# A change to a kernel

A Trainium2 kernel in raw Bass. Each change is traced through the code before it is run; then its result is given, and at the end why.

## The inputs

From the reference program:

~~~python
D_MODEL = 1024
BATCH = 1
SEQ = 512
DEPTH = 1
D_MIX = D_MODEL
D_POOL = D_MIX // 2
POOL_WINDOWS = (2, 4, 8, 16)
N_POOL_GROUPS = len(POOL_WINDOWS)
POOL_GROUP = D_POOL // N_POOL_GROUPS
D_SSM = D_MIX - D_POOL
SSM_GROUP = 16
N_SSM_GROUPS = D_SSM // SSM_GROUP
SSM_STATE = 64
N_DIR = 2
DT_MIN = 0.001
DT_MAX = 0.1
N_EXPERT_GROUPS = 4
EXPERTS_PER_GROUP = 8
TOP_K_IN_GROUP = 2
D_EXPERT = D_MODEL // 4
D_PLE = 256
RMS_EPS = 1e-6
kernel_name = 'hymba_pool_s5_hmoe_block'
F32 = jnp.float32
~~~

The reference program's inputs, by name, type and shape:

~~~text
x: float32 [1, 512, 1024]
p: float32 [1, 1, 512, 256]
g_mix: float32 [1, 1024]
w_in: float32 [1, 1024, 1024]
pool_w: float32 [1, 4, 128, 128]
pool_scale: float32 [1, 512]
ssm_a_re: float32 [1, 2, 32, 64]
ssm_a_im: float32 [1, 2, 32, 64]
ssm_log_dt: float32 [1, 2, 32]
ssm_b_re: float32 [1, 2, 32, 64, 16]
ssm_b_im: float32 [1, 2, 32, 64, 16]
ssm_c_re: float32 [1, 2, 32, 16, 64]
ssm_c_im: float32 [1, 2, 32, 16, 64]
ssm_d: float32 [1, 512]
glu_w: float32 [1, 512, 512]
glu_b: float32 [1, 512]
w_out: float32 [1, 1024, 1024]
g_ffn: float32 [1, 1024]
router_grp_w: float32 [1, 1024, 4]
router_grp_b: float32 [1, 4]
router_exp_w: float32 [1, 4, 1024, 8]
router_exp_b: float32 [1, 4, 8]
exp_w_gate: float32 [1, 4, 8, 1024, 256]
exp_w_up: float32 [1, 4, 8, 1024, 256]
exp_w_down: float32 [1, 4, 8, 256, 1024]
g_ple: float32 [1, 1024]
ple_gate_w: float32 [1, 1024, 1024]
ple_gate_b: float32 [1, 1024]
ple_proj_w: float32 [1, 256, 1024]
g_final: float32 [1024]
~~~

## The kernel

This version passes the check below. Parts that the changes do not touch are left out, as marked.

~~~python
from contextlib import ExitStack
import concourse.bass as bass
import numpy as np
from concourse import mybir
ALU = mybir.AluOpType
ACT = mybir.ActivationFunctionType
AX = mybir.AxisListType
F32 = mybir.dt.float32
I32 = mybir.dt.int32
P = 128
T = 512
DM = 1024
NT = T // P
KC = DM // P
DP = 512
WINDOWS = (2, 4, 8, 16)
PAD = 8
PW_ = T + 2 * PAD
G = 32
CH = 16
NS = 64
L = 8
NCH = T // L
GB = 8
NB = G // GB
# ... lines 26 to 28 left out
DE = 256
DPLE = 256
EPS = 1e-6
CAP = 64
ROUNDS = T // CAP
PIECE = 2048
NPIECE = 18
# ... lines 36 to 59 left out
    half = (np.arange(P) // CAP).astype(np.float32)[:, None]
# ... lines 61 to 63 left out
C_ID, C_TRI, C_ONE, C_EDGE, C_NUM, C_LOW, C_PAIR, C_HALF, C_PLACE, C_END = (
    0, 128, 256, 384, 448, 480, 488, 496, 497, 625)
def at(t, parts, off, dims):
    p0, p1 = parts
    width = t.shape[1]
    return bass.AP(t, p0 * width + off, [[width, p1 - p0]] + [list(d) for d in dims])
def dr(a, off, dims):
    return bass.AP(a.tensor, off, [list(d) for d in dims])
def least(eng, sem, value):
    if isinstance(value, int) and value <= 0:
        return
    eng.wait_ge(sem, value)
class Chain:
    def __init__(self, eng, sem):
        self.eng, self.sem, self.n = eng, sem, 0
    def do(self, ins):
        ins.then_inc(self.sem, 1)
        self.n += 1
        return self.n
    def settle(self):
        self.eng.wait_ge(self.sem, self.n)
def build(nc, A, out):
    ctx = ExitStack()
    with ctx:
        def sb(name, width, dt=F32):
            return ctx.enter_context(nc.sbuf_tensor(name, [P, width], dt))
        def sem(name):
            return ctx.enter_context(nc.semaphore(name))
        def scratch(name, shape, dt=F32):
            return nc.dram_tensor(name, shape, dt, kind="Internal").ap()
        ALL = (0, P)
        FWD, BWD = (0, NS), (NS, P)
        ring = sb("ring", 12 * PIECE)
        h = sb("h", NT * DM)
        big = sb("big", KC * DM)
        ut = sb("ut", KC * T)
        moe = sb("moe", 6144)
        zbuf = sb("zbuf", NB * T + 4 * PW_)
        cst = sb("cst", C_END)
        rw = sb("rw", KC * (NG + NE))
        vec = sb("vec", 24 + 12)
        small = sb("small", 64 + 8 * G)
# ... lines 106 to 116 left out
        vrow = sb("vrow", P)
        bank = [ctx.enter_context(nc.psum_tensor(f"bank{k}", [P, 512], F32)) for k in range(8)]
        V_MIX, V_FFN, V_PLE, V_POOL, V_D, V_GLU = 0, 8, 16, 24, 28, 32
        S_SS, S_RS, S_EPS, S_W1, S_W2, S_SS2, S_RS2, S_SS3, S_RS3, S_SS4, S_RS4, S_WARM = (
            0, 4, 8, 12, 16, 20, 24, 28, 32, 36, 40, 44)
        S_A2, S_T1, S_T2 = 64, 64 + 4 * G, 64 + 6 * G
        R_CW, R_CWN = 0, 4608
        R_U = 9216
        R_BB, R_BBI = R_U + 2048, R_U + 2048 + 528
        R_CL = R_BB + 1056
        R_W = R_CL + 1024
# ... lines 128 to 144 stand in the diff
        XG = ((moe, M_XG), (moe, M_XG + DM), (ut, 2 * DM), (ut, 3 * DM))
        Z_SSM, Z_POOL = 0, NB * T
        Q = {}
        q = 0
        for name, n in (("gm", NT), ("d4", NT * 4), ("e4", NT * 4), ("gs", NT), ("gp", NT),
# ... lines 150 to 154 left out
                        ("pa", 2 * NT * 32), ("pb", 2 * NT * 32), ("r1", NT), ("r2", NT), ("e1", NT), ("e2", NT), ("mx", 1)):
            Q[name] = q
# ... lines 157 to 163 stand in the diff
        pairs_d = scratch("pairs_d", [4 * T, DM // 2])
        ld_c, ld_small, ld_vec, ld_win0, ld_win1, ld_b, ld_craw, ld_poolw = (
            sem(n) for n in ("ld_c", "ld_small", "ld_vec", "ld_win0", "ld_win1", "ld_b", "ld_craw", "ld_poolw"))
        ld_x = [sem(f"ld_x{t}") for t in range(NT)]
        ld_wout0, ld_wout1, ld_glu, ld_ppw, ld_wple, ld_fin = (
            sem(n) for n in ("ld_wout0", "ld_wout1", "ld_glu", "ld_ppw", "ld_wple", "ld_fin"))
        gu_ready = [sem(f"gu_ready{k}") for k in range(NPIECE // 3)]
        down_ready = [sem(f"down_ready{k}") for k in range(NPIECE // 3)]
        dve_step, pool_step = sem("dve_step"), sem("pool_step")
# ... lines 173 to 193 stand in the diff
        d4_done, df_done, ex_done, mask_done, rank_ps, place_done, tbl_ps, slot_done, tbl_filled, tbl_set, idx_done = (
            sem(n) for n in ("d4_done", "df_done", "ex_done", "mask_done", "rank_ps", "place_done", "tbl_ps", "slot_done",
# ... lines 196 to 205 left out
        comb, r_done, gate_ps, gate_in, gate_sb, gated, fin_done = (
            sem(n) for n in ("comb", "r_done", "gate_ps", "gate_in", "gate_sb", "gated", "fin_done"))
        stored = sem("stored")
        ident = at(cst, ALL, C_ID, [[1, P]])
# ... lines 210 to 219 stand in the diff
        def place(p):
# ... lines 221 to 223 left out
        E_WPLE, E_PPW, E_PIN, E_PPT = 6 * PIECE, 10 * PIECE, 11 * PIECE, 11 * PIECE + NT * DPLE
# ... lines 225 to 232 left out
        def vcol(c):
            return at(vec, ALL, c, [[1, 1]])
# ... lines 235 to 242 left out
        def weights(eng, p):
            slot = p % NPIECE // 3
            load_piece(eng, p // 3, p % 3, place(p), gu_ready[slot] if p % 3 < 2 else down_ready[slot])
        @block.sync
        def _(sp):
# ... lines 248 to 276 stand in the diff
            sp.dma_start(at(moe, ALL, M_PW, [[P, 4], [1, P]]),
                         dr(A["pool_w"], 0, [[P, P], [P * P, 4], [1, P]])).then_inc(ld_poolw, 16)
# ... lines 279 to 288 left out
            for m in range(NB):
                sp.wait_ge(zs_done, m + 1)
                for g in range(GB):
                    sp.dma_start(dr(z_d, (m * GB + g) * NCH, [[G * NCH, CH], [CH * G * NCH, L], [1, NCH]]),
                                 at(zbuf, (CH * g, CH * g + CH), Z_SSM + m * T, [[NCH, L], [1, NCH]])
                                 ).then_inc(zs_stored, 16)
# ... lines 295 to 334 stand in the diff
                weights(sp, p)
# ... lines 336 to 383 left out
        def _(act):
            def copy(o, i, signal):
# ... lines 386 to 398 stand in the diff
                act.wait_ge(ss_done, t + 1)
                act.activation(at(small, ALL, S_RS + t, [[1, 1]]), at(small, ALL, S_SS + t, [[1, 1]]), ACT.Sqrt,
                               bias=at(small, ALL, S_EPS, [[1, 1]]), scale=1.0 / DM).then_inc(rms_root, 1)
            act.wait_ge(ld_small, 64)
            act.activation(at(ring, (0, G), R_LAM + 2 * P + 2, [[1, 2]]), at(ring, (0, G), R_LAM + 2 * P, [[1, 2]]),
# ... lines 404 to 419 stand in the diff
                     at(bank[m % 2], ALL, 0, [[L, NCH], [1, L]]), zs_done)
# ... lines 421 to 432 left out
            def wt_out(b):
                for hb in range(2):
# ... lines 435 to 437 left out
                    for ri in range(2):
                        copy(at(moe, ALL, M_WT + (b % 2) * 2048 + ri * 1024 + hb * 512, [[1, 512]]),
# ... lines 440 to 520 stand in the diff
                act.activation(at(moe, (0, CAP), M_SG, [[1, DE]]), at(bank[1 + e % 2], (0, CAP), 0, [[1, DE]]),
                               ACT.Silu).then_inc(sg_sb, 1)
# ... lines 523 to 576 left out
        def _(dve):
            own = Chain(dve, dve_step)
            def tt(o, a, b, op):
                return dve.tensor_tensor(o, a, b, op)
            def seq(ins):
                own.do(ins)
                own.settle()
# ... lines 584 to 606 left out
            seq(dve.scalar_tensor_tensor(lam(5), lam(6), -TP2, lam(5), ALU.mult, ALU.add))
# ... lines 608 to 614 stand in the diff
            seq(tt(lam(10), are, are, ALU.mult))
# ... lines 616 to 631 left out
            seq(tt(lam(6), lam(6), lam(7), ALU.subtract))
# ... lines 633 to 640 stand in the diff
                by = lo + n - 1
# ... lines 642 to 661 left out
            own.do(dve.tensor_copy(at(small, ALL, S_A2 + 2 * G, [[1, G]]), grid(pi + 8 * G, [[1, G]])))
# ... lines 663 to 679 stand in the diff
                    if b:
                        dve.wait_ge(wt_ps, 2 * b + hb - 1)
                    g0 = b * GB + hb * 4
                    gsc = [[P, 4], [CH, L], [1, CH]]
# ... lines 684 to 695 left out
                    own.settle()
# ... lines 697 to 710 stand in the diff
                tt(t2, a_im2, grid(prev, [[G, 2], [1, G]]), ALU.mult).then_inc(scan_a, 1)
                dve.wait_ge(scan_a, n * 3 + 1)
                tt(grid(new, [[1, 2 * G]]), grid(new, [[1, 2 * G]]), at(lanes, ALL, PS_T1, [[1, 2 * G]]),
                   ALU.add).then_inc(scan_a, 1)
                dve.wait_ge(scan_a, n * 3 + 3)
# ... lines 716 to 736 stand in the diff
                   at(ring, ALL, R_YC + m * T, [[NCH, L], [1, NCH]]), ALU.mult).then_inc(cat_done, 1)
# ... lines 738 to 950 left out
        def _(pool):
            own = Chain(pool, pool_step)
            def seq(ins):
                own.do(ins)
                own.settle()
# ... lines 956 to 960 left out
            for off in (0, PAD + T):
# ... lines 962 to 967 stand in the diff
                own.settle()
                seq(pool.tensor_copy(at(ring, FWD, pc, [[1, 9 * G]]), at(ring, FWD, pw, [[1, 9 * G]])))
# ... lines 970 to 996 stand in the diff
                while n < w:
                    width = PW_ - 2 * n + 1
                    dst = M_PT + k * PW_
# ... lines 1000 to 1008 left out
                                              ALU.mult))
# ... lines 1010 to 1016 stand in the diff
                pool.tensor_tensor(hv, hv, at(moe, ALL, M_PT + (n % 2) * 512, [[1, 512]]), ALU.add
# ... lines 1018 to 1091 left out
        def _(pe):
            def mm(o, a, b, start, stop, loose=False):
                return pe.matmul(o, a, b, start=start, stop=stop, skip_group_check=loose)
# ... lines 1095 to 1103 stand in the diff
                pe.wait_ge(xn_done, t + 1)
                for j in range(KC):
                    last = pe.transpose(bank[j][:, t * P:(t + 1) * P], at(moe, ALL, M_XN + t * DM + j * P, [[1, P]]),
# ... lines 1107 to 1111 left out
            pe.wait_ge(lam_done, 1)
            for k, src in enumerate((12, 13, 14, 15)):
# ... lines 1114 to 1120 stand in the diff
            pe.transpose(bank[6][:, 0:12], at(vrow, (0, 12), 0, [[1, P]]), at(cst, (0, 12), C_ID, [[1, 12]])
                         ).then_inc(c_ps, 1)
# ... lines 1123 to 1135 stand in the diff
                least(pe, e_done, 4 * b)
                for ri in range(2):
                    for g in range(GB):
                        last = mm(bank[B_E + ri][:, g * NCH:(g + 1) * NCH],
                                  at(moe, ALL, M_WT + (b % 2) * 2048 + ri * 1024 + g * P, [[1, P]]),
                                  rv(R_U + (b * GB + g) * NCH, NCH), True, True)
                last.then_inc(e_ps, 1)
            def w_rows(b):
                for hb in range(2):
                    pe.wait_ge(w_built, 2 * b + hb + 1)
                    least(pe, wt_done, 2 * (2 * b + hb))
                    for ri in range(2):
                        for g in range(4 * hb, 4 * hb + 4):
                            last = pe.transpose(bank[B_WT + ri][:, (g % 4) * P:(g % 4 + 1) * P],
# ... lines 1150 to 1190 stand in the diff
                for c in chunks:
                    if n == 0 and c >= 4:
                        pe.wait_ge(cat_done, c - 3)
                    last = mm(bank[dst][:, :], at(ut, ALL, c * T + t * P, [[1, P]]),
                              at(big, ALL, c * DM + half * 512, [[1, 512]]), c == chunks[0], c == chunks[-1])
                return last
            def wout0(n):
                least(pe, wo0_sb, n - 2)
# ... lines 1199 to 1241 stand in the diff
                for j in range(KC):
                    last = pe.transpose(bank[2 * t + j // 4][:, (j % 4) * P:(j % 4 + 1) * P],
# ... lines 1244 to 1394 left out
~~~

## The check

Each version is built for the chip and then run in the instruction-level simulator with its race detector on. The run must end, and the outputs must be finite and agree with the reference within bounds. A version can fail by a data race, a semaphore race, a deadlock, NaN or inf, wrong values, a read of memory that it has not written, or a refusal by the build. The simulator fills memory that was never written with NaN and refuses most reads of bytes that still belong to an earlier tile.

## Change 1, to the kernel above

~~~diff
--- before.py
+++ after.py
@@ -128,17 +128,19 @@
         R_T = R_W + 2048
         R_X = R_T + 4096
         R_CRAW = R_CW
+        R_K = R_W
         R_PW = R_T
         R_PC = R_PW + 18 * G
-        R_COEF = R_PC + 18 * G
-        R_TMP = R_COEF + 2 * G
+        R_CS, R_CD = R_PC + 27 * G, R_PC + 27 * G + 512
+        R_TMP = R_CD + 512
         R_GLU = R_T
         R_Y = R_U
         R_YC = R_X
         R_ZG = R_X + 2048
         R_LAM = R_X
         R_BRAW = R_X + 2560
-        assert R_TMP + 2 * 1152 <= R_X and R_X + 65 * 64 <= 12 * PIECE
+        assert R_TMP + 1152 <= R_X and R_X + 65 * 64 <= 12 * PIECE
+        B_KB, KB = 0, 48
         M_WT, M_XO, M_XN = 0, 0, 0
         M_PT, M_PW = 4096, 4096 + 2 * PW_
         M_XT, M_HG, M_SG, M_HT, M_XG = 0, 2048, 2176, 2432, 4096
@@ -157,7 +159,6 @@
             q += n
         assert q <= 4096
         z_d = scratch("z_d", [P, G * NCH])
-        y_d = scratch("y_d", [P, G * NCH])
         k_d = scratch("k_d", [G * CH, 15 * CH])
         v_d = scratch("v_d", [T, DM])
         tbl_d = scratch("tbl_d", [T * NE, 1], I32)
@@ -173,21 +174,21 @@
         ss_done, rms_root, rstd_done, turned_ps, ut_done = (
             sem(n) for n in ("ss_done", "rms_root", "rstd_done", "turned_ps", "ut_done"))
         xn_done, vec_done = sem("xn_done"), sem("vec_done")
-        c_ps, c_done, lam_dt, lam_arg, lam_exp, lam_red, lam_sin, lam_done, lam_ps, lam_lane = (
+        c_ps, c_done, lam_dt, lam_arg, lam_exp, lam_red, lam_sin, lam_done, lam_ps = (
             sem(n) for n in ("c_ps", "c_done", "lam_dt", "lam_arg", "lam_exp", "lam_red", "lam_sin",
-                             "lam_done", "lam_ps", "lam_lane"))
+                             "lam_done", "lam_ps"))
+        ld_gain, kb_done = sem("ld_gain"), sem("kb_done")
         pow_done, pin_done = sem("pow_done"), sem("pin_done")
         win_ps, zs_done, zs_stored = sem("win_ps"), sem("zs_done"), sem("zs_stored")
         u_ready = [sem(f"u_ready{m}") for m in range(NB)]
-        yc_ready = [sem(f"yc_ready{m}") for m in range(NB)]
         w_built, wt_ps, wt_done, e_ps, e_done = (
             sem(n) for n in ("w_built", "wt_ps", "wt_done", "e_ps", "e_done"))
         cw_built, k_ps, k_done, k_stored, toep_ready, tu_done = (
             sem(n) for n in ("cw_built", "k_ps", "k_done", "k_stored", "toep_ready", "tu_done"))
         zp_ps, zp_done, diff_done, a_ps, a_done, wo0_ps, wo0_sb, wo0_done = (
             sem(n) for n in ("zp_ps", "zp_done", "diff_done", "a_ps", "a_done", "wo0_ps", "wo0_sb", "wo0_done"))
-        scan_a, scan_b, xo_re, xo_im, y_ps, y_sb, y_stored = (
-            sem(n) for n in ("scan_a", "scan_b", "xo_re", "xo_im", "y_ps", "y_sb", "y_stored"))
+        scan_a, scan_b, xo_fwd, xo_bwd, y_ps, y_even, y_odd, yt_ps = (
+            sem(n) for n in ("scan_a", "scan_b", "xo_fwd", "xo_bwd", "y_ps", "y_even", "y_odd", "yt_ps"))
         yd_done, zg_done, glu_ps, gate_done, cat_done, wo1_ps, h_done = (
             sem(n) for n in ("yd_done", "zg_done", "glu_ps", "gate_done", "cat_done", "wo1_ps", "h_done"))
         v_done, v_stored, log_ps, logit_sb = sem("v_done"), sem("v_stored"), sem("log_ps"), sem("logit_sb")
@@ -210,10 +211,14 @@
         ident32 = at(cst, (0, 32), C_ID, [[1, 32]])
         B_PIN, B_TMP, B_WT, B_E = 2, 3, 4, 6
         PS_A2, PS_T1, PS_T2 = 0, 4 * G, 6 * G
-        K_FWD, K_BWD, K_MID = 0, 1, 2
+        K_BANK = (4, 5, 6, 7, 2, 0)
         Y_BANK, A_BANK = (0, 1, 2, 4), (5, 6, 7)
-        def k_place(hh, dst):
-            return (4 + 2 * hh, 0) if dst == K_FWD else (5 + 2 * hh, 0) if dst == K_BWD else (4 + 2 * hh, 448)
+        YT_BANK, G_BANK = (3, 0, 5, 1), (2, 4, 7, 6)
+        XO_CUT = (0, 12, 24, 36, 48, 58, NCH)
+        ZP_ORDER, M_ORDER = (3, 2, 1, 0), (0, 2, 1, 3)
+        def y_split(b):
+            return (at(ring, ALL, R_Y + b // 2 * 2 * T + b % 2 * 4 * CH, [[CH, 4], [P, L], [1, CH]]),
+                    at(bank[Y_BANK[b]], ALL, 0, [[P, 4], [CH, L], [1, CH]]))
         PP_BANK = (0, 2, 6, 7)
         ROOT3 = tuple(NT + t + 1 for t in range(NT))
         ROOT4 = tuple(2 * NT + t + 1 for t in range(NT))
@@ -248,29 +253,24 @@
             sp.dma_start(cst[:, :], A["consts"]).then_inc(ld_c, 16)
             for t in range(NT):
                 sp.dma_start(at(h, ALL, t * DM, [[1, DM]]), x_d[t * P:(t + 1) * P, :]).then_inc(ld_x[t], 16)
-            for n, name in enumerate(("ssm_a_re", "ssm_a_im")):
-                sp.dma_start(at(ring, (0, G), R_LAM + n * P, [[NS, 2], [1, NS]]),
-                             dr(A[name], 0, [[NS, G], [G * NS, 2], [1, NS]])).then_inc(ld_small, 16)
-            for d in range(2):
-                sp.dma_start(at(ring, (0, G), R_LAM + 2 * P + d, [[1, 1]]),
-                             dr(A["ssm_log_dt"], d * G, [[1, G], [1, 1]])).then_inc(ld_small, 16)
             sp.dma_start(at(big, ALL, 0, [[DP, KC], [1, DP]]),
                          dr(A["w_in"], DP, [[KC * DM, P], [DM, KC], [1, DP]])).then_inc(ld_win0, 16)
-            for n, name in enumerate(("g_mix", "g_ffn", "g_ple")):
-                sp.dma_start(at(vec, ALL, 8 * n, [[1, KC]]), dr(A[name], 0, [[KC, P], [1, KC]])).then_inc(ld_vec, 16)
-            for n, name in enumerate(("pool_scale", "ssm_d", "glu_b")):
-                sp.dma_start(at(vrow, (4 * n, 4 * n + 4), 0, [[1, P]]),
-                             dr(A[name], 0, [[P, 4], [1, P]])).then_inc(ld_vec, 16)
+            for n, name in enumerate(("ssm_b_re", "ssm_b_im")):
+                for d in range(2):
+                    sp.dma_start(at(ring, (d * NS, d * NS + NS), R_BRAW + n * G * CH, [[CH, G], [1, CH]]),
+                                 dr(A[name], d * G * NS * CH, [[CH, NS], [NS * CH, G], [1, CH]])
+                                 ).then_inc(ld_b, 16)
             for n, name in enumerate(("ssm_c_re", "ssm_c_im")):
                 for d in range(2):
                     sp.dma_start(at(ring, ALL, R_CRAW + n * 4 * P + d * NS, [[P, NB], [1, NS]]),
                                  dr(A[name], d * G * CH * NS, [[NS, P], [GB * CH * NS, NB], [1, NS]])
                                  ).then_inc(ld_craw, 16)
-            for n, name in enumerate(("ssm_b_re", "ssm_b_im")):
-                for d in range(2):
-                    sp.dma_start(at(ring, (d * NS, d * NS + NS), R_BRAW + n * G * CH, [[CH, G], [1, CH]]),
-                                 dr(A[name], d * G * NS * CH, [[CH, NS], [NS * CH, G], [1, CH]])
-                                 ).then_inc(ld_b, 16)
+            for n, name in enumerate(("pool_scale", "ssm_d", "glu_b")):
+                sp.dma_start(at(vrow, (4 * n, 4 * n + 4), 0, [[1, P]]),
+                             dr(A[name], 0, [[P, 4], [1, P]])).then_inc(ld_vec, 16)
+            for n, name in enumerate(("g_ffn", "g_ple")):
+                sp.dma_start(at(vec, ALL, 8 + 8 * n, [[1, KC]]), dr(A[name], 0, [[KC, P], [1, KC]])
+                             ).then_inc(ld_vec, 16)
             sp.dma_start(at(big, ALL, KC * DP, [[DP, KC], [1, DP]]),
                          dr(A["w_in"], 0, [[KC * DM, P], [DM, KC], [1, DP]])).then_inc(ld_win1, 16)
             sp.wait_ge(turned_ps, 1)
@@ -295,40 +295,34 @@
                 sp.wait_ge(zs_stored, 16 * GB * (m + 1))
                 sp.dma_start(at(ring, ALL, R_U + m * T, [[1, T]]),
                              dr(z_d, m * T, [[G * NCH, P], [1, T]])).then_inc(u_ready[m], 16)
-            sp.wait_ge(win_ps, NB)
+            sp.wait_ge(zp_ps, NB)
+            sp.dma_start(at(big, ALL, 4 * DM, [[DM, 4], [1, DM]]),
+                         dr(A["w_out"], 4 * P * DM, [[DM, P], [P * DM, 4], [1, DM]])).then_inc(ld_wout1, 16)
+            sp.wait_ge(k_ps, 6)
             sp.dma_start(at(big, ALL, 0, [[DM, 4], [1, DM]]),
                          dr(A["w_out"], 0, [[DM, P], [P * DM, 4], [1, DM]])).then_inc(ld_wout0, 16)
+            sp.wait_ge(k_done, 6)
             for hh in range(2):
-                sp.wait_ge(k_done, 3 * (hh + 1))
-                for q in range(4):
-                    sp.dma_start(dr(k_d, (hh * 16 + q) * CH * 15 * CH,
-                                    [[15 * CH, CH], [4 * CH * 15 * CH, 4], [1, 15 * CH]]),
-                                 at(ring, (32 * q, 32 * q + CH), R_W + hh * 960, [[240, 4], [1, 240]])
+                for row, slot, lag, n in ((0, 1, 8, 7), (CH, 2, 0, 7), (2 * CH, 0, 7, 1)):
+                    p0 = hh * NS + row
+                    sp.dma_start(dr(k_d, hh * 16 * CH * 15 * CH + lag * CH,
+                                    [[15 * CH, CH], [CH * 15 * CH, 16], [1, n * CH]]),
+                                 at(ring, (p0, p0 + CH), R_K + slot * CH, [[9 * CH, 16], [1, n * CH]])
                                  ).then_inc(k_stored, 16)
-            sp.wait_ge(k_stored, 16 * 8)
+            sp.wait_ge(k_stored, 16 * 6)
             sp.wait_ge(cw_built, NB)
             for s in range(L):
                 sp.dma_start(at(ring, (CH * s, CH * s + CH), R_T, [[P, G], [1, P]]),
                              dr(k_d, (L - 1 - s) * CH, [[15 * CH, CH], [CH * 15 * CH, G], [1, P]])
                              ).then_inc(toep_ready, 16)
-            sp.wait_ge(zp_ps, NB)
-            sp.dma_start(at(big, ALL, 4 * DM, [[DM, 4], [1, DM]]),
-                         dr(A["w_out"], 4 * P * DM, [[DM, P], [P * DM, 4], [1, DM]])).then_inc(ld_wout1, 16)
             sp.wait_ge(tu_done, 1)
             sp.dma_start(at(ring, ALL, R_GLU, [[DP, 4], [1, DP]]),
                          dr(A["glu_w"], 0, [[DP, P], [P * DP, 4], [1, DP]])).then_inc(ld_glu, 16)
-            sp.wait_ge(xo_re, 4)
-            sp.wait_ge(xo_im, 4)
-            for m in range(NB):
-                sp.wait_ge(y_sb, m + 1)
-                sp.dma_start(dr(y_d, m * T, [[G * NCH, P], [1, T]]),
-                             at(ring, ALL, R_Y + m * T, [[1, T]])).then_inc(y_stored, 16)
-                sp.wait_ge(y_stored, 16 * (m + 1))
-                for g in range(GB):
-                    sp.dma_start(at(ring, (CH * g, CH * g + CH), R_YC + m * T, [[NCH, L], [1, NCH]]),
-                                 dr(y_d, (m * GB + g) * NCH, [[G * NCH, CH], [CH * G * NCH, L], [1, NCH]])
-                                 ).then_inc(yc_ready[m], 16)
-            for p in range(6):
+            sp.wait_ge(y_ps, NB)
+            for p in range(4):
+                weights(sp, p)
+            sp.wait_ge(yt_ps, NB)
+            for p in range(4, 6):
                 weights(sp, p)
             sp.wait_ge(cat_done, NB)
             for p in range(6, 12):
@@ -386,13 +380,20 @@
                 act.activation(o, i, ACT.Copy).then_inc(signal, 1)
             def mean_root(src, junk, ss, t, done):
                 act.activation(junk, src, ACT.Square, accum_out=at(small, ALL, ss + t, [[1, 1]])).then_inc(done, 1)
-            def warm(k):
-                act.activation(at(small, ALL, S_WARM + k, [[1, 1]]), at(small, ALL, S_EPS, [[1, 1]]), ACT.Sqrt)
+            def warm(k, function=ACT.Sqrt):
+                act.activation(at(small, ALL, S_WARM + k, [[1, 1]]), at(small, ALL, S_EPS, [[1, 1]]), function)
             def take(j, gain):
                 act.activation(at(ut, ALL, j * T, [[1, T]]), bank[j][:, :], ACT.Copy, scale=vcol(gain + j)
                                ).then_inc(ut_done, 1)
+            act.dma_start(at(vec, ALL, V_MIX, [[1, KC]]), dr(A["g_mix"], 0, [[KC, P], [1, KC]])).then_inc(ld_gain, 16)
+            for n, name in enumerate(("ssm_a_re", "ssm_a_im")):
+                act.dma_start(at(ring, (0, G), R_LAM + n * P, [[NS, 2], [1, NS]]),
+                              dr(A[name], 0, [[NS, G], [G * NS, 2], [1, NS]])).then_inc(ld_small, 16)
+            for d in range(2):
+                act.dma_start(at(ring, (0, G), R_LAM + 2 * P + d, [[1, 1]]),
+                              dr(A["ssm_log_dt"], d * G, [[1, G], [1, 1]])).then_inc(ld_small, 16)
             act.wait_ge(eps_set, 1)
-            warm(0)
+            warm(0, ACT.Sqrt)
             for t in range(NT):
                 act.wait_ge(ld_x[t], 16)
                 mean_root(at(h, ALL, t * DM, [[1, DM]]), at(moe, ALL, M_XN + t * DM, [[1, DM]]), S_SS, t, ss_done)
@@ -404,16 +405,14 @@
                            ACT.Exp).then_inc(lam_dt, 1)
             act.wait_ge(lam_arg, 1)
             act.activation(lam(4), lam(3), ACT.Exp).then_inc(lam_exp, 1)
-            act.wait_ge(turned_ps, 1)
-            act.wait_ge(ld_vec, 96)
-            for j in range(0, KC, 2):
-                take(j, V_MIX)
+            warm(1, ACT.Sin)
             act.wait_ge(lam_red, 1)
             act.activation(lam(8), lam(7), ACT.Sin).then_inc(lam_sin, 1)
             act.activation(lam(9), lam(7), ACT.Sin, scale=0.5).then_inc(lam_sin, 1)
-            act.wait_ge(lam_ps, 1)
-            copy(at(ring, ALL, R_PW + G, [[9 * G, 2], [1, G]]), at(bank[7], ALL, 0, [[G, 2], [1, G]]), lam_lane)
-            copy(at(ring, ALL, R_COEF, [[1, 2 * G]]), bank[7][:, 64:128], lam_lane)
+            act.wait_ge(turned_ps, 1)
+            act.wait_ge(ld_gain, 16)
+            for j in range(0, KC, 2):
+                take(j, V_MIX)
             def zs_out(m):
                 act.wait_ge(win_ps, m + 1)
                 copy(at(zbuf, ALL, Z_SSM + m * T, [[1, NCH], [NCH, L]]),
@@ -440,81 +439,91 @@
                              bank[B_WT + ri][:, :], wt_done)
             def e_out(b):
                 act.wait_ge(e_ps, b + 1)
-                for ri in range(2):
-                    src = bank[B_E + ri]
-                    copy(at(ring, FWD, R_X + 64 + ri * G + b * GB, [[1, GB], [64, NCH]]),
-                         at(src, FWD, 0, [[NCH, GB], [1, NCH]]), e_done)
-                    copy(at(ring, BWD, R_X + 64 * NCH + ri * G + b * GB, [[1, GB], [-64, NCH]]),
-                         at(src, BWD, 0, [[NCH, GB], [1, NCH]]), e_done)
-            def zp_out(m):
-                act.wait_ge(zp_ps, m + 1)
-                copy(at(zbuf, ALL, Z_POOL + m * PW_ + PAD, [[1, T]]), bank[m % 2][:, :], zp_done)
+                src = bank[B_E]
+                copy(at(ring, FWD, R_X + 64 + b * GB, [[1, GB], [64, NCH]]),
+                     at(src, FWD, 0, [[NCH, GB], [1, NCH]]), e_done)
+                copy(at(ring, BWD, R_X + 64 * NCH + b * GB, [[1, GB], [-64, NCH]]),
+                     at(src, BWD, 0, [[NCH, GB], [1, NCH]]), e_done)
+            def zp_out(i):
+                act.wait_ge(zp_ps, i + 1)
+                copy(at(zbuf, ALL, Z_POOL + ZP_ORDER[i] * PW_ + PAD, [[1, T]]), bank[i % 2][:, :], zp_done)
+            def xo_out(c):
+                a, b = XO_CUT[c:c + 2]
+                act.wait_ge(scan_b, b - 2)
+                copy(at(moe, FWD, M_XO + a, [[NCH, 2 * G], [1, b - a]]),
+                     at(ring, FWD, R_X + 64 * a, [[1, 2 * G], [64, b - a]]), xo_fwd)
+                if b < NCH:
+                    copy(at(moe, BWD, M_XO + NCH - b, [[NCH, 2 * G], [1, b - a]]),
+                         at(ring, BWD, R_X + 64 * (b - 1), [[1, 2 * G], [-64, b - a]]), xo_bwd)
             zs_out(1)
+            zs_out(2)
             wt_out(0)
-            zs_out(2)
+            zs_out(3)
             wt_out(1)
-            zs_out(3)
             e_out(0)
+            zp_out(0)
             wt_out(2)
-            zp_out(0)
             e_out(1)
             wt_out(3)
+            e_out(2)
+            e_out(3)
             zp_out(1)
-            e_out(2)
             zp_out(2)
-            e_out(3)
+            xo_out(0)
             zp_out(3)
             act.wait_ge(wt_ps, 2 * NB)
-            for hh in range(2):
-                act.wait_ge(k_ps, hh + 1)
-                for dst, off, n in ((K_BWD, 0, 112), (K_MID, 112, 16), (K_FWD, 128, 112)):
-                    src, col = k_place(hh, dst)
-                    copy(at(ring, ALL, R_W + hh * 960 + off, [[240, 4], [1, n]]),
-                         at(bank[src], ALL, col, [[n, 4], [1, n]]), k_done)
-            for m in range(4):
-                act.wait_ge(a_ps, m + 1)
-                act.activation(at(ut, ALL, m * T, [[1, T]]), bank[A_BANK[m % 3]][:, :], ACT.Copy, scale=vcol(V_POOL + m)
+            for k in range(6):
+                n = 3 * 9 * CH if k < 5 else 9 * CH
+                act.wait_ge(k_ps, k + 1)
+                copy(at(ring, ALL, R_K + k * 27 * CH, [[1, n]]), bank[K_BANK[k]][:, 0:n], k_done)
+            xo_out(1)
+            warm(2, ACT.Gelu_apprx_tanh)
+            for i, m in enumerate(ZP_ORDER):
+                act.wait_ge(a_ps, i + 1)
+                act.activation(at(ut, ALL, m * T, [[1, T]]), bank[A_BANK[i % 3]][:, :], ACT.Copy, scale=vcol(V_POOL + m)
                                ).then_inc(a_done, 1)
             def wo0_out(n):
                 act.wait_ge(wo0_ps, n + 1)
                 least(act, wo0_done, n - 1)
                 copy(at(moe, ALL, M_PT + (n % 2) * 512, [[1, 512]]), bank[A_BANK[n % 3]][:, :], wo0_sb)
+            xo_out(2)
             for n in range(4):
                 wo0_out(n)
-            act.wait_ge(scan_b, NCH - 1)
-            for gh in range(2):
-                copy(at(moe, FWD, M_XO + gh * 16 * NCH, [[NCH, 16], [1, NCH]]),
-                     at(ring, FWD, R_X + gh * 16, [[1, 16], [64, NCH]]), xo_re)
-                copy(at(moe, BWD, M_XO + gh * 16 * NCH, [[NCH, 16], [1, NCH]]),
-                     at(ring, BWD, R_X + 64 * (NCH - 1) + gh * 16, [[1, 16], [-64, NCH]]), xo_re)
+            xo_out(3)
             wo0_out(4)
             wo0_out(5)
-            act.wait_ge(tu_done, 1)
-            for b in range(NB):
+            xo_out(4)
+            wo0_out(6)
+            xo_out(5)
+            for b in (0, 2):
                 act.wait_ge(y_ps, b + 1)
-                copy(at(ring, ALL, R_Y + b * T, [[1, T]]), bank[Y_BANK[b]][:, :], y_sb)
-            for m in range(NB):
-                act.wait_ge(yd_done, m + 1)
+                copy(*y_split(b), y_even)
+            for i, m in enumerate(M_ORDER):
+                act.wait_ge(yd_done, i + 1)
                 act.activation(at(ring, ALL, R_ZG + m * T, [[1, T]]), at(ring, ALL, R_YC + m * T, [[1, T]]),
                                ACT.Gelu_apprx_tanh).then_inc(zg_done, 1)
-                if m >= 2:
-                    wo0_out(m + 4)
+                if i == 1:
+                    wo0_out(7)
+            warm(3, ACT.Sigmoid)
             for m in range(NB):
                 act.wait_ge(glu_ps, m + 1)
-                act.activation(at(ring, ALL, R_YC + m * T, [[1, T]]), bank[m][:, :], ACT.Sigmoid,
+                act.activation(at(ring, ALL, R_YC + m * T, [[1, T]]), bank[G_BANK[m]][:, :], ACT.Sigmoid,
                                bias=vcol(V_GLU + m)).then_inc(gate_done, 1)
+            warm(4, ACT.Sqrt)
             for t in range(NT):
                 act.wait_ge(h_done, 2 * (t + 1))
                 mean_root(at(h, ALL, t * DM, [[1, DM]]), at(zbuf, ALL, t * DM, [[1, DM]]), S_SS2, t, ss_done)
                 act.wait_ge(ss_done, NT + t + 1)
                 act.activation(at(small, ALL, S_RS2 + t, [[1, 1]]), at(small, ALL, S_SS2 + t, [[1, 1]]), ACT.Sqrt,
                                bias=at(small, ALL, S_EPS, [[1, 1]]), scale=1.0 / DM).then_inc(rms_root, 1)
+            warm(5, ACT.Exp)
             act.wait_ge(d4_done, 1)
             act.activation(at(ut, ALL, Q["e4"], [[1, NT * 4]]), at(ut, ALL, Q["d4"], [[1, NT * 4]]), ACT.Exp
                            ).then_inc(ex_done, 1)
             act.wait_ge(df_done, 1)
             act.activation(at(ut, ALL, Q["ex"], [[1, NT]]), at(ut, ALL, Q["df"], [[1, NT]]), ACT.Exp
                            ).then_inc(ex_done, 1)
+            warm(6, ACT.Silu)
             def silu(e):
                 act.wait_ge(gu_ps, e + 1)
                 least(act, hg_sb, 2 * e)
@@ -608,7 +617,7 @@
             seq(dve.scalar_tensor_tensor(lam(5), lam(6), -TP3, lam(5), ALU.mult, ALU.add))
             dve.tensor_scalar(lam(7), lam(5), PI_LO, -PI_LO, ALU.min, ALU.max).then_inc(lam_red, 1)
             dve.wait_ge(turned_ps, 1)
-            dve.wait_ge(ld_vec, 96)
+            dve.wait_ge(ld_gain, 16)
             for j in range(1, KC, 2):
                 dve.tensor_scalar(at(ut, ALL, j * T, [[1, T]]), bank[j][:, :], vcol(V_MIX + j), None, ALU.mult
                                   ).then_inc(ut_done, 1)
@@ -633,8 +642,9 @@
             tt(lam(15), lam(6), lam(10), ALU.mult).then_inc(lam_done, 1)
             def grid(off, dims):
                 return at(ring, ALL, off, dims)
-            dve.wait_ge(lam_lane, 2)
+            dve.wait_ge(lam_ps, 1)
             pr, pi = R_PW, R_PW + 9 * G
+            own.do(dve.tensor_copy(grid(R_PW + G, [[9 * G, 2], [1, G]]), at(bank[7], ALL, 0, [[G, 2], [1, G]])))
             own.do(dve.memset(grid(pr, [[1, G]]), 1.0))
             own.do(dve.memset(grid(pi, [[1, G]]), 0.0))
             for lo, n in ((1, 1), (1, 2), (1, 4)):
@@ -663,17 +673,24 @@
             own.do(dve.tensor_scalar(at(small, ALL, S_A2 + 3 * G, [[1, G]]), grid(pi + 8 * G, [[1, G]]), -1.0, None, ALU.mult))
             dve.wait_ge(ld_b, 64)
             gc = [[CH, G], [1, CH]]
-            cr, ci = grid(R_COEF, [[1, G], [0, CH]]), grid(R_COEF + G, [[1, G], [0, CH]])
+            cr, ci = at(bank[7], ALL, 2 * G, [[1, G], [0, CH]]), at(bank[7], ALL, 3 * G, [[1, G], [0, CH]])
             br, bi = grid(R_BRAW, gc), grid(R_BRAW + 512, gc)
-            own.do(dve.memset(grid(R_BB + 512, [[1, 16]]), 0.0))
-            own.do(dve.memset(grid(R_BBI + 512, [[1, 16]]), 0.0))
+            tmp = at(bank[B_TMP], ALL, 0, gc)
             own.do(tt(grid(R_BB, gc), cr, br, ALU.mult))
-            own.do(tt(grid(R_TMP, gc), ci, bi, ALU.mult))
+            own.do(tt(tmp, ci, bi, ALU.mult))
+            own.settle()
+            own.do(tt(grid(R_BB, gc), grid(R_BB, gc), tmp, ALU.subtract))
             own.do(tt(grid(R_BBI, gc), cr, bi, ALU.mult))
-            own.do(tt(grid(R_TMP + 512, gc), ci, br, ALU.mult))
             own.settle()
-            own.do(tt(grid(R_BB, gc), grid(R_BB, gc), grid(R_TMP, gc), ALU.subtract))
-            own.do(tt(grid(R_BBI, gc), grid(R_BBI, gc), grid(R_TMP + 512, gc), ALU.add))
+            seq(tt(tmp, ci, br, ALU.mult))
+            own.do(tt(grid(R_BBI, gc), grid(R_BBI, gc), tmp, ALU.add))
+            def e_out(b):
+                dve.wait_ge(e_ps, b + 1)
+                src = bank[B_E + 1]
+                dve.tensor_copy(at(ring, FWD, R_X + 64 + G + b * GB, [[1, GB], [64, NCH]]),
+                                at(src, FWD, 0, [[NCH, GB], [1, NCH]])).then_inc(e_done, 1)
+                dve.tensor_copy(at(ring, BWD, R_X + 64 * NCH + G + b * GB, [[1, GB], [-64, NCH]]),
+                                at(src, BWD, 0, [[NCH, GB], [1, NCH]])).then_inc(e_done, 1)
             dve.wait_ge(pin_done, 4)
             for b in range(NB):
                 for hb in range(2):
@@ -697,14 +714,27 @@
                     seq(tt(tmp, pw_i, b_r, ALU.mult))
                     tt(w_i, w_i, tmp, ALU.add).then_inc(w_built, 1)
                     dve.wait_ge(w_built, 2 * b + hb + 1)
+                if b == NB - 2:
+                    e_out(0)
             dve.memset(grid(R_X, [[1, 64]]), 0.0).then_inc(x_zero, 1)
             seq(dve.tensor_copy(at(bank[B_TMP], ALL, PS_A2, [[1, 4 * G]]), at(small, ALL, S_A2, [[1, 4 * G]])))
+            dve.wait_ge(win_ps, NB)
+            kb = [[KB * G, 2], [KB, G], [1, CH]]
+            bb = [[R_BBI - R_BB, 2], [CH, G], [1, CH]]
+            own.do(dve.memset(at(big, FWD, B_KB + CH, kb), 0.0))
+            own.do(dve.memset(at(big, BWD, B_KB, kb), 0.0))
+            e_out(1)
+            own.do(dve.tensor_copy(at(big, FWD, B_KB, kb), at(ring, FWD, R_BB, bb)))
+            own.do(dve.tensor_copy(at(big, BWD, B_KB + CH, kb), at(ring, BWD, R_BB, bb)))
+            e_out(2)
+            dve.tensor_copy(at(big, ALL, B_KB + 2 * CH, kb), grid(R_BB, bb)).then_inc(kb_done, 1)
+            e_out(3)
+            own.settle()
             dve.wait_ge(x_zero, 1)
             dve.wait_ge(e_done, 16)
             lanes = bank[B_TMP]
             a_re2, a_im2 = at(lanes, ALL, PS_A2, [[G, 2], [1, G]]), at(lanes, ALL, PS_A2 + 2 * G, [[G, 2], [1, G]])
             t1, t2 = at(lanes, ALL, PS_T1, [[G, 2], [1, G]]), at(lanes, ALL, PS_T2, [[G, 2], [1, G]])
-            UNROLL = 9
             def scan_step(n):
                 prev, new = R_X + n * 64 + 64, R_X + n * 64 + 128
                 tt(t1, a_re2, grid(prev, [[G, 2], [1, G]]), ALU.mult).then_inc(scan_a, 1)
@@ -716,21 +746,18 @@
                 tt(grid(new, [[G, 2], [1, G]]), grid(new, [[G, 2], [1, G]]),
                    at(lanes, ALL, PS_T2 + G, [[-G, 2], [1, G]]), ALU.add).then_inc(scan_b, 1)
                 dve.wait_ge(scan_b, n + 1)
-            assert (NCH - 1) % UNROLL == 0
-            with dve.Fori(0, (NCH - 1) // UNROLL) as i:
-                for u in range(UNROLL):
-                    scan_step(i * UNROLL + u)
-            for gh in range(2):
-                dve.tensor_copy(at(moe, FWD, M_XO + 2048 + gh * 16 * NCH, [[NCH, 16], [1, NCH]]),
-                                at(ring, FWD, R_X + G + gh * 16, [[1, 16], [64, NCH]])).then_inc(xo_im, 1)
-                dve.tensor_copy(at(moe, BWD, M_XO + 2048 + gh * 16 * NCH, [[NCH, 16], [1, NCH]]),
-                                at(ring, BWD, R_X + 64 * (NCH - 1) + G + gh * 16, [[1, 16], [-64, NCH]])
-                                ).then_inc(xo_im, 1)
-            for m in range(NB):
-                dve.wait_ge(yc_ready[m], 16 * GB)
-                yc = at(ring, ALL, R_YC + m * T, [[1, T]])
-                dve.scalar_tensor_tensor(yc, at(zbuf, ALL, Z_SSM + m * T, [[1, T]]), vcol(V_D + m), yc,
-                                         ALU.mult, ALU.add).then_inc(yd_done, 1)
+            for n in range(NCH - 2):
+                scan_step(n)
+            a, b = XO_CUT[-2:]
+            dve.tensor_copy(at(moe, BWD, M_XO + NCH - b, [[NCH, 2 * G], [1, b - a]]),
+                            at(ring, BWD, R_X + 64 * (b - 1), [[1, 2 * G], [-64, b - a]])).then_inc(xo_bwd, 1)
+            for b in (1, 3):
+                dve.wait_ge(y_ps, b + 1)
+                dve.tensor_copy(*y_split(b)).then_inc(y_odd, 1)
+            for i, m in enumerate(M_ORDER):
+                dve.wait_ge(yt_ps, i + 1)
+                dve.scalar_tensor_tensor(at(ring, ALL, R_YC + m * T, [[1, T]]), at(zbuf, ALL, Z_SSM + m * T, [[1, T]]),
+                                         vcol(V_D + m), bank[YT_BANK[m]][:, :], ALU.mult, ALU.add).then_inc(yd_done, 1)
             for m in range(NB):
                 dve.wait_ge(gate_done, m + 1)
                 tt(at(ut, ALL, (4 + m) * T, [[1, L], [L, NCH]]), at(ring, ALL, R_ZG + m * T, [[NCH, L], [1, NCH]]),
@@ -962,6 +989,10 @@
                 own.do(pool.memset(at(zbuf, ALL, Z_POOL + off, [[PW_, 4], [1, PAD]]), 0.0))
             def grid(off, dims):
                 return at(ring, ALL, off, dims)
+            pool.wait_ge(c_done, 2)
+            cl, cn = grid(R_CL, [[1, 512]]), grid(R_CL + 512, [[1, 512]])
+            own.do(pool.tensor_tensor(grid(R_CS, [[1, 512]]), cn, cl, ALU.add))
+            own.do(pool.tensor_tensor(grid(R_CD, [[1, 512]]), cn, cl, ALU.subtract))
             pool.wait_ge(pow_done, 1)
             for ri in range(2):
                 pw, pc = R_PW + ri * 9 * G, R_PC + ri * 9 * G
@@ -970,27 +1001,26 @@
                 seq(pool.tensor_copy(at(ring, BWD, pc, [[1, G]]), at(ring, BWD, pw, [[1, G]])))
                 seq(pool.tensor_copy(at(ring, BWD, pc + G, [[G, 8], [1, G]]),
                                         at(ring, BWD, pw + 8 * G, [[-G, 8], [1, G]])))
-            pool.wait_ge(c_done, 2)
+            seq(pool.tensor_tensor(grid(R_PC + 18 * G, [[1, 9 * G]]), grid(R_PC, [[1, 9 * G]]),
+                                   grid(R_PC + 9 * G, [[1, 9 * G]]), ALU.add))
             for b in range(NB):
                 g0 = b * GB
                 gsc = [[9 * CH, GB], [CH, 9], [1, CH]]
-                pw_r = grid(R_PC + g0, [[1, GB], [G, 9], [0, CH]])
-                pw_i = grid(R_PC + 9 * G + g0, [[1, GB], [G, 9], [0, CH]])
-                c_r = grid(R_CL + g0 * CH, [[CH, GB], [0, 9], [1, CH]])
-                c_n = grid(R_CL + 512 + g0 * CH, [[CH, GB], [0, 9], [1, CH]])
+                pw_r, pw_i, pw_s = (grid(R_PC + k * 9 * G + g0, [[1, GB], [G, 9], [0, CH]]) for k in range(3))
+                c_r, c_s, c_d = (grid(k + g0 * CH, [[CH, GB], [0, 9], [1, CH]]) for k in (R_CL, R_CS, R_CD))
                 o_r, o_n = grid(R_CW + g0 * 9 * CH, gsc), grid(R_CWN + g0 * 9 * CH, gsc)
-                tmp = grid(R_TMP + 1152, gsc)
+                tmp = grid(R_TMP, gsc)
                 own.settle()
-                own.do(pool.tensor_tensor(o_r, pw_r, c_r, ALU.mult))
-                own.do(pool.tensor_tensor(tmp, pw_i, c_n, ALU.mult))
-                own.do(pool.tensor_tensor(o_n, pw_r, c_n, ALU.mult))
+                own.do(pool.tensor_tensor(tmp, pw_s, c_r, ALU.mult))
+                own.do(pool.tensor_tensor(o_r, pw_i, c_d, ALU.mult))
+                own.do(pool.tensor_tensor(o_n, pw_r, c_s, ALU.mult))
                 own.settle()
-                seq(pool.tensor_tensor(o_r, o_r, tmp, ALU.add))
-                seq(pool.tensor_tensor(tmp, pw_i, c_r, ALU.mult))
+                seq(pool.tensor_tensor(o_r, tmp, o_r, ALU.add))
                 pool.tensor_tensor(o_n, o_n, tmp, ALU.subtract).then_inc(cw_built, 1)
                 pool.wait_ge(cw_built, b + 1)
-            for i, w in enumerate(WINDOWS):
-                pool.wait_ge(zp_done, i + 1)
+            for n, i in enumerate(ZP_ORDER):
+                w = WINDOWS[i]
+                pool.wait_ge(zp_done, n + 1)
                 z = Z_POOL + i * PW_
                 src, base, n, k = zbuf, z, 1, 0
                 own.settle()
@@ -1010,7 +1040,7 @@
                 own.settle()
                 zi = at(zbuf, ALL, z + PAD, [[1, T]])
                 pool.tensor_tensor(zi, at(moe, ALL, mean, [[1, T]]), zi, ALU.subtract).then_inc(diff_done, 1)
-                pool.wait_ge(diff_done, i + 1)
+                pool.wait_ge(diff_done, n + 1)
             for n in range(2 * NT):
                 pool.wait_ge(wo0_sb, n + 1)
                 hv = at(h, ALL, n * 512, [[1, 512]])
@@ -1095,9 +1125,10 @@
             def rv(off, n, parts=ALL):
                 return at(ring, parts, off, [[1, n]])
             def win(m, dst, col):
-                for j in range(KC):
+                order = (1, 3, 5, 7, 0, 2, 4, 6)
+                for j in order:
                     last = mm(bank[dst][:, :], at(big, ALL, col + j * DP + m * P, [[1, P]]),
-                              at(ut, ALL, j * T, [[1, T]]), j == 0, j == KC - 1)
+                              at(ut, ALL, j * T, [[1, T]]), j == order[0], j == order[-1])
                 return last
             pe.wait_ge(ld_c, 16)
             for t in range(NT):
@@ -1114,7 +1145,7 @@
                 last = pe.transpose(bank[7][:, k * G:(k + 1) * G], lam(src), ident32)
             last.then_inc(lam_ps, 1)
             pe.wait_ge(ld_craw, 64)
-            pe.wait_ge(ld_vec, 96)
+            pe.wait_ge(ld_vec, 80)
             for ri in range(2):
                 for m in range(NB):
                     pe.transpose(bank[4 + ri][:, m * P:(m + 1) * P], rv(R_CRAW + ri * 512 + m * P, P), ident)
@@ -1123,13 +1154,13 @@
             def z_ssm(m):
                 least(pe, zs_done, m - 1)
                 win(m, m % 2, 0).then_inc(win_ps, 1)
-            def z_pool(m):
+            def z_pool(i):
                 pe.wait_ge(ld_win1, 16)
-                if m < 2:
-                    pe.wait_ge(zs_done, m + 3)
+                if i < 2:
+                    pe.wait_ge(zs_done, i + 3)
                 else:
-                    pe.wait_ge(zp_done, m - 1)
-                win(m, m % 2, KC * DP).then_inc(zp_ps, 1)
+                    pe.wait_ge(zp_done, i - 1)
+                win(ZP_ORDER[i], i % 2, KC * DP).then_inc(zp_ps, 1)
             def end_states(b):
                 pe.wait_ge(wt_done, 4 * (b + 1))
                 pe.wait_ge(u_ready[b], 16)
@@ -1150,41 +1181,42 @@
                                                 rv(R_W + ri * 1024 + g * P, P), ident)
                     last.then_inc(wt_ps, 1)
             z_ssm(1)
+            z_ssm(2)
             pe.wait_ge(c_done, 2)
             pe.wait_ge(vec_done, 1)
-            pe.wait_ge(lam_lane, 2)
             w_rows(0)
-            z_ssm(2)
+            z_ssm(3)
             w_rows(1)
-            z_ssm(3)
             end_states(0)
+            z_pool(0)
             w_rows(2)
-            z_pool(0)
             end_states(1)
             w_rows(3)
+            end_states(2)
+            end_states(3)
             z_pool(1)
-            end_states(2)
             z_pool(2)
-            end_states(3)
             z_pool(3)
             pe.wait_ge(wt_done, 4 * NB)
             pe.wait_ge(e_done, 4 * NB)
             pe.wait_ge(cw_built, NB)
-            for hh in range(2):
-                for i in range(4):
-                    for q in range(4):
-                        g = hh * 16 + 4 * i + q
-                        rows = slice(32 * q, 32 * q + 32)
-                        for dst, parts, slot, n in ((K_FWD, FWD, 1, 112), (K_BWD, BWD, 2, 112), (K_MID, ALL, 0, 16)):
-                            to, col = k_place(hh, dst)
-                            for k, (b_off, c_off) in enumerate(((R_BB, R_CW), (R_BBI, R_CWN))):
-                                last = mm(bank[to][rows, col + i * n:col + (i + 1) * n], rv(b_off + g * CH, 32, parts),
-                                          rv(c_off + g * 9 * CH + slot * CH, n, parts), k == 0, k == 1)
-                last.then_inc(k_ps, 1)
-            def pool_out(m):
-                pe.wait_ge(diff_done, m + 1)
-                least(pe, a_done, m - 2)
-                mm(bank[A_BANK[m % 3]][:, :], at(moe, ALL, M_PW + m * P, [[1, P]]),
+            pe.wait_ge(kb_done, 1)
+            pe.wait_ge(zp_done, 3)
+            for pos in range(16):
+                dst, col = bank[K_BANK[pos // 3]], pos % 3 * 9 * CH
+                for hh in range(2):
+                    g = hh * 16 + pos
+                    for k, c_off in enumerate((R_CW, R_CWN)):
+                        last = mm(dst[hh * NS:(hh + 1) * NS, col:col + 9 * CH],
+                                  at(big, ALL, B_KB + (k * G + g) * KB, [[1, NS]]),
+                                  rv(c_off + g * 9 * CH, 9 * CH), k == 0, k == 1)
+                if pos % 3 == 2 or pos == 15:
+                    last.then_inc(k_ps, 1)
+            def pool_out(i):
+                m = ZP_ORDER[i]
+                pe.wait_ge(diff_done, i + 1)
+                least(pe, a_done, i - 2)
+                mm(bank[A_BANK[i % 3]][:, :], at(moe, ALL, M_PW + m * P, [[1, P]]),
                    at(zbuf, ALL, Z_POOL + m * PW_ + PAD, [[1, T]]), True, True).then_inc(a_ps, 1)
             def wout(n, dst, chunks):
                 t, half = n // 2, n % 2
@@ -1199,43 +1231,63 @@
                 wout(n, A_BANK[n % 3], range(4)).then_inc(wo0_ps, 1)
             pe.wait_ge(ld_poolw, 16 * 8)
             pe.wait_ge(k_done, 6)
-            for m in range(4):
-                pool_out(m)
+            for i in range(4):
+                pool_out(i)
             pe.wait_ge(ld_wout0, 16)
             pe.wait_ge(a_done, 4)
-            for n in range(3):
+            for n in range(4):
                 wout0(n)
             pe.wait_ge(toep_ready, 16 * L)
             pe.wait_ge(zp_done, 4)
+            def chunk_rows(b, hh):
+                return bank[Y_BANK[b]][hh * NS:(hh + 1) * NS, :]
             for b in range(NB):
-                for g in range(GB):
-                    gg = b * GB + g
-                    last = mm(bank[Y_BANK[b]][:, g * NCH:(g + 1) * NCH], rv(R_T + gg * P, P), rv(R_U + gg * NCH, NCH),
-                              g == 0, False, True)
+                for k in range(4):
+                    for hh in range(2):
+                        g = 16 * hh + 4 * b + k
+                        last = mm(chunk_rows(b, hh)[:, k * P:(k + 1) * P], rv(R_U + g * NCH, NCH), rv(R_T + g * P, P),
+                                  k == 0, False, True)
             last.then_inc(tu_done, 1)
-            for n in range(3, 6):
+            for n in range(4, 7):
                 wout0(n)
+            def y_rows(b):
+                for k in range(4):
+                    for ri, c_off in enumerate((R_CW, R_CWN)):
+                        for hh in range(2):
+                            g = 16 * hh + 4 * b + k
+                            last = mm(chunk_rows(b, hh)[:, k * P:(k + 1) * P],
+                                      at(moe, ALL, M_XO + ri * 2048 + g * NCH, [[1, NCH]]),
+                                      rv(c_off + g * 9 * CH + CH, P), False, k == 3 and ri == 1, True)
+                last.then_inc(y_ps, 1)
+            def y_turned(m):
+                hh, half = m // 2, m % 2
+                pe.wait_ge(y_even, half + 1)
+                pe.wait_ge(y_odd, half + 1)
+                parts = (hh * NS, (hh + 1) * NS)
+                for s in range(L):
+                    last = pe.transpose(bank[YT_BANK[m]][:, s * NCH:(s + 1) * NCH],
+                                        at(ring, parts, R_Y + half * 2 * T + s * P, [[1, P]]),
+                                        at(cst, parts, C_ID + hh * NS, [[1, NS]]))
+                last.then_inc(yt_ps, 1)
+            pe.wait_ge(xo_fwd, len(XO_CUT) - 1)
+            pe.wait_ge(xo_bwd, len(XO_CUT) - 1)
             for b in range(NB):
-                pe.wait_ge(xo_re, 2 * (b // 2 + 1))
-                pe.wait_ge(xo_im, 2 * (b // 2 + 1))
-                for g in range(GB):
-                    gg = b * GB + g
-                    for ri, c_off in enumerate((R_CW, R_CWN)):
-                        last = mm(bank[Y_BANK[b]][:, g * NCH:(g + 1) * NCH], rv(c_off + gg * 9 * CH + CH, P),
-                                  at(moe, ALL, M_XO + ri * 2048 + gg * NCH, [[1, NCH]]), False,
-                                  g == GB - 1 and ri == 1, True)
-                last.then_inc(y_ps, 1)
+                y_rows(b)
+            pe.wait_ge(wo0_sb, 7)
+            y_turned(0)
+            y_turned(2)
+            wout0(7)
+            y_turned(1)
+            y_turned(3)
             pe.wait_ge(ld_glu, 16)
-            pe.wait_ge(y_sb, NB)
-            for c, n in enumerate((None, None, 6, 7)):
-                if n:
-                    wout0(n)
-                pe.wait_ge(zg_done, c + 1)
-                for m in range(NB):
-                    last = mm(bank[m][:, :], rv(R_GLU + c * DP + m * P, P), rv(R_ZG + c * T, T),
-                              c == 0, c == NB - 1)
-                    if c == NB - 1:
-                        last.then_inc(glu_ps, 1)
+            pe.wait_ge(wo0_sb, 8)
+            for m in range(NB):
+                for i, c in enumerate(M_ORDER):
+                    if m == 0:
+                        pe.wait_ge(zg_done, i + 1)
+                    last = mm(bank[G_BANK[m]][:, :], rv(R_GLU + c * DP + m * P, P), rv(R_ZG + c * T, T),
+                              i == 0, i == NB - 1)
+                last.then_inc(glu_ps, 1)
             pe.wait_ge(ld_wout1, 16)
             def turned(src, base, ready, t):
                 pe.wait_ge(ready, t + 1)
~~~

### Trace

1. The diff in order.
   - Constants: R_K, R_CS, R_CD and R_TMP move inside `ring`; B_KB and KB place a block in `big`; `y_d` goes.
   - Semaphores: lam_lane, yc_ready, xo_re, xo_im, y_sb and y_stored go; ld_gain, kb_done, xo_fwd, xo_bwd, y_even, y_odd and yt_ps come.
   - Tables: K_BANK, YT_BANK, G_BANK, XO_CUT, ZP_ORDER, M_ORDER.
   - SP: load order, kernel taps via k_d, w_out halves, piece waits.
   - ACT: five loads on its own queue, table warm-ups, half of e_out, xo_out in cuts, new K copies.
   - DVE: lam copied from bank 7, tmp in bank 3, half of e_out, kb block, unrolled scan, y splits, yd from PSUM.
   - Pool: c sums and differences, three-multiply complex product, window loop in ZP_ORDER.
   - PE: win order, z_pool order, K matmuls, toeplitz rows by chunk, y transposes, glu by m.

2. Ring layout. R_PC = R_PW + 576, R_CS = R_PC + 864, R_CD = R_CS + 512, R_TMP = R_CD + 512. Relative to R_T, R_TMP is 576 + 864 + 1024 = 2464, and 2464 + 1152 = 3616, below R_X at R_T + 4096. This fits, and the toeplitz load over R_T waits `cw_built` at NB, which follows Pool's last use.

3. Coefficients in PSUM. `cr, ci` read bank 7 columns 64 to 127 while `br, bi` are in SBUF, so each tensor_tensor has one PSUM input; the PSUM page allows VectorE at most one. The subtract takes R_BB (SBUF) and tmp (bank 3), again one. Can PE write bank 7 meanwhile? end_states(0) writes banks 6 and 7 only after `wt_done` 4, which needs `w_built` from DVE, later in DVE's code. Ordered.

4. e_done now has two producers, ACT and DVE, two increments each per b. end_states(b) waits `4 * b`. For b = 1 only four increments are possible before e_ps reaches 2, so 4 means all of block 0. For b = 3, 12 is again the full total available. No ambiguity. DVE's e_out(0) sits after the b = 2 build and waits e_ps 1; PE reaches end_states(0) after w_rows(1), needing only w_built 4. No cycle.

5. The kb block. DVE waits `win_ps` NB before writing big columns 0 to 3071, where w_in's SSM half was read by the last z_ssm. memset FWD at CH and BWD at 0, then copies into the complementary columns, then the third column group: all 48 columns get written. The stationary slice `[[1, NS]]` is 64 wide from a 48 stride, so it reads 16 columns into the next group's block. For k = 1, g = 31 it ends at (63·48) + 64 = 3088, sixteen columns past the block, where the old w_in values still stand; those were loaded, and give only output rows 48 to 63, which are not stored (rows 0, 16 and 32 are). Finite and unused. kb_done rides the last copy, and the earlier writes come from the same DVE queue; the copies over the memset regions are disjoint. The DRAM order of w_out after `k_ps` 6 covers reuse.

6. K banks. K_BANK 4, 5 follow wt_done, 6 and 7 follow e_done, 0 follows `zp_done` 3: z_pool trips use banks 0, 1, 0, 1, so bank 0's last drain is the third. Closed by that line.

7. Scan cuts. State j is written by step j − 2, so states below b need scan_b ≥ b − 2, which is what xo_out waits. The last cut b = 64 needs 62, and `range(NCH - 2)` issues 62 steps. xo_out(0) waits 10, ahead of zp_out(3); z_pool(3) needs only zp_done 2. The scan waits e_done 16, and those copies precede it on both engines. No cycle.

8. Pool's window loop, now `for n, i in enumerate(ZP_ORDER):`. First trip: n = 0, i = 3, w = WINDOWS[3] = 16. `pool.wait_ge(zp_done, n + 1)` waits 1, right. Next comes the unchanged line `src, base, n, k = zbuf, z, 1, 0`. Does it rebind the loop counter? It does: n is now 1 and serves as the doubling width. `while n < w:` cannot leave while n is below 16, so whatever the omitted body does to n, at exit n ≥ 16 (16 if it doubles 1, 2, 4, 8, 16).

9. The end of that trip: `...subtract).then_inc(diff_done, 1)` and then `pool.wait_ge(diff_done, n + 1)`. With n ≥ 16 the wait is for at least 17. diff_done is incremented once per trip, on Pool itself; four trips give at most 4, and at this point it is 1. Before the change the wait was `i + 1`, and i was not rebound, so the value was 1. Could a later line restore n before the wait? The printed lines between the mean and the wait are `own.settle()`, zi and the tensor_tensor; none assigns n. The omitted lines 1000 to 1008 could do so only after the while has ended, and nothing printed suggests it.

10. Consequences. Pool stops on trip 1 with diff_done at 1. PE's pool_out(0) (m = 3) passes `diff_done` 1, then pool_out(1) waits 2 and stays. ACT waits `a_ps` 2, so the later xo_out calls never run, wout0 never runs, DVE waits y_ps, SP waits tu_done. Nothing else increments diff_done. Other trips would wait 9, 5 and 3 in turn, but the first never ends.

11. Remaining places. y_split writes disjoint even and odd halves of R_Y, and y_turned waits both counts. YT_BANK 3 holds scan lanes until the scan ends; y_even follows it through y_ps. YT_BANK 0, 5 and 1 reuse Y and A banks: banks 0 and 1 are Y banks 0 and 1, covered by y_even and y_odd, and bank 5 is covered by `wo0_sb` 7. glu bank 7 and 6 follow `wo0_sb` 8. None of these is reached in a run anyway.

12. Weighing: the accesses before the window loop are ordered by the waits traced, and the unreachable wait of step 9 holds on every schedule. The forecast is that Pool hangs at its first window, and all engines stall behind it.

Verdict before the run: it deadlocks (chance of passing: 3 in 100).

### Result

The version deadlocked.

~~~text
DeadlockException: Deadlock detected!
simulate(): machine quiescent with 30 timeline(s) still parked — deadlock:
  core 0 I-147: parked on SemWait { wait: SyncWait { sync_type: semaphore, id: 169, ant_name: Some("tu_done"), wait_mode: sem_ge_imm, wait_value: Some(1), wait_reg: None }, receive_overhead_ns: 0 }
  core 0 I-1583: parked on SemWait { wait: SyncWait { sync_type: semaphore, id: 182, ant_name: Some("y_ps"), wait_mode: sem_ge_imm, wait_value: Some(2), wait_reg: None }, receive_overhead_ns: 7 }
  core 0 I-2258: parked on SemWait { wait: SyncWait { sync_type: semaphore, id: 172, ant_name: Some("diff_done"), wait_mode: sem_ge_imm, wait_value: Some(17), wait_reg: None }, receive_overhead_ns: 8 }
[cut]
~~~

## Trying a fix

Steps 8 to 10 found it: the uncut `diff_done` line waits for 17, the rebound 16 plus 1; the `y_ps` and `tu_done` lines are its consequence. Renaming the window counter `trip` mends both waits; no other printed loop rebinds a counter that it still needs.

~~~diff
--- before.py
+++ after.py
@@ -1019,7 +1019,7 @@
                 pool.tensor_tensor(o_n, o_n, tmp, ALU.subtract).then_inc(cw_built, 1)
                 pool.wait_ge(cw_built, b + 1)
-            for n, i in enumerate(ZP_ORDER):
+            for trip, i in enumerate(ZP_ORDER):
                 w = WINDOWS[i]
-                pool.wait_ge(zp_done, n + 1)
+                pool.wait_ge(zp_done, trip + 1)
                 z = Z_POOL + i * PW_
                 src, base, n, k = zbuf, z, 1, 0
@@ -1041,5 +1041,5 @@
                 zi = at(zbuf, ALL, z + PAD, [[1, T]])
                 pool.tensor_tensor(zi, at(moe, ALL, mean, [[1, T]]), zi, ALU.subtract).then_inc(diff_done, 1)
-                pool.wait_ge(diff_done, n + 1)
+                pool.wait_ge(diff_done, trip + 1)
             for n in range(2 * NT):
                 pool.wait_ge(wo0_sb, n + 1)
~~~

The waits on `zp_done` and `diff_done` become 1, 2, 3, 4, matching one increment per window, while `n` stays free for the doubling. No count or space changes. The remaining risk lies in code the hang kept from running: the output projection, the chunked y rows, their transposes and the reused banks. Their printed waits appear ordered, so a pass is likely, but left-out lines could still hide a second fault. Chance of passing: 82 in 100.

The patched version passed the check.

The patched version, not run on a chip, passes: the run confirms that the rebound counter was the fault and that the later projection, y and gate stages run to the end. It does not prove each memory-order argument of the trace for its own sake. The patch cures the fault, adds no order and gives up no overlap and no part of the change. No other printed place needs mending. Of the two waits that the patch rewrites, only the one on `diff_done` was wrong: `enumerate` sets `n` anew at the head of each trip, ahead of the wait on `zp_done`, so that wait already had its right value.

## Why change 1 failed

A wait for at least a count can end only if the increments that do not depend on its end reach that count. Here the increments are Pool's own, one per window, so at each window's wait the value may be at most the number of windows done by then. Before the change `i` was both window index and trip count, and no printed line of the body assigned it.

A chip would hang as well, because nothing printed raises `diff_done` far enough. The Trainium skill, under "Debugging Trainium Hangs", lists unsatisfiable semaphore waits as a usual cause. Not run on a chip.

The trace in hindsight. The forecast was right. Steps 8 and 9 decided it, and both hold. The later waits of 9, 5 and 3 in step 10 also agree with windows 8, 4 and 2.

Step 8 left open how n grows in the left-out lines, but its bound of 16 needs only the `while` condition; the message settles that n ended at 16. Step 10's stall of SP and DVE agrees with the other two parked waits that are shown.

The failing run stopped before the stages behind the window loop, so it could not test step 11 or the later cuts of step 7. The K banks of step 6 and the scan lay before the stop: SP was parked at `tu_done`, after its waits on `k_ps` and `k_done`, and DVE at `y_ps`, after the scan. The patched version ran them and passed, and no second fault showed.

To carry over. When a loop header in a generator of engine instructions gains a new counter name, or its body a new assignment, check the body for a rebinding of the counter before a semaphore value is computed from it, and compare that value with the number of increments that can arrive without that wait having ended.
